# A change to a kernel

A Trainium2 kernel in Tile. Each change is traced through the code before it is run; then its result is given, and at the end why.

## The inputs

From the reference program:

~~~python
D_MODEL = 1024
BATCH = 1
SEQ = 512
DEPTH = 2
CTX_LEN = 256
GRID_W = 64
HEAD_DIM = 64
A_HEADS = 8
A_KV_HEADS = 2
A_WINDOW = 128
A_BLOCK = 128
B_HEADS = 8
NA_KH = 8
NA_KW = 16
NA_QCOLS = 16
NA_BAND = 32
C_HEADS = 4
C_DK = 128
C_DV = 128
D_HEADS = 4
D_DK = 64
D_DV = 128
D_GATE_RANK = 16
D_GATE_NORM = 16.0
CHUNK = 32
N_BRANCH = 4
D_FF = 4 * D_MODEL
ROPE_BASE = 10000.0
EPS = 1e-6
NEG_INF = -1e30
A_QW = A_HEADS * HEAD_DIM
A_KVW = A_KV_HEADS * HEAD_DIM
B_W = B_HEADS * HEAD_DIM
C_KW = C_HEADS * C_DK
C_VW = C_HEADS * C_DV
D_KW = D_HEADS * D_DK
D_VW = D_HEADS * D_DV
BRANCH_W = 512
IN_NAMES = ('a_q', 'a_k', 'a_v', 'b_q', 'b_k', 'b_v', 'c_q', 'c_f_fwd', 'c_f_bwd', 'c_i', 'c_g',
            'd_q', 'd_k', 'd_v', 'd_gk_fwd', 'd_gk_bwd', 'd_g', 'merge')
IN_SIZES = (A_QW, A_KVW, A_KVW, B_W, B_W, B_W, C_KW, C_KW, C_KW, C_VW, C_VW,
            D_KW, D_KW, D_VW, D_GATE_RANK, D_GATE_RANK, D_VW, N_BRANCH * D_MODEL)
IN_WIDTH = sum(IN_SIZES)
def setup_inputs(seed: int = 0) -> dict:
    key = jax.random.key(seed)
    ks = jax.random.split(key, 20)
    f32 = jnp.float32
    def nrm(k, shape, s):
        return jax.random.normal(k, shape, f32) * s
    return {
        'x': nrm(ks[0], (BATCH, SEQ, D_MODEL), 1.0),
        'c': nrm(ks[1], (BATCH, D_MODEL), 1.0),
        'ctx': nrm(ks[2], (BATCH, CTX_LEN, D_MODEL), 1.0),
        'c_ctx': nrm(ks[3], (D_MODEL,), 1.0),
        'w_mod': nrm(ks[4], (DEPTH, D_MODEL, 6 * D_MODEL), 0.5 * D_MODEL ** -0.5),
        'b_mod': nrm(ks[5], (DEPTH, 6 * D_MODEL), 0.02),
        'norm_gains': 1.0 + nrm(ks[6], (DEPTH, 4, D_MODEL), 0.1),
        'w_in': nrm(ks[7], (DEPTH, D_MODEL, IN_WIDTH), D_MODEL ** -0.5),
        'a_sink': nrm(ks[8], (DEPTH, A_HEADS), 0.5),
        'b_rel_bias': nrm(ks[9], (DEPTH, B_HEADS, 2 * NA_KH - 1, 2 * NA_KW - 1), 0.5),
        'c_lower_bounds': nrm(ks[10], (DEPTH, C_KW), 0.1),
        'c_norm': 1.0 + nrm(ks[11], (DEPTH, C_DV), 0.1),
        'd_gate_up': nrm(ks[12], (DEPTH, 2, D_GATE_RANK, D_KW), D_GATE_RANK ** -0.5),
        'd_gate_bias': nrm(ks[13], (DEPTH, 2, D_KW), 0.1),
        'd_norm': 1.0 + nrm(ks[14], (DEPTH, D_DV), 0.1),
        'w_branch': nrm(ks[15], (DEPTH, N_BRANCH, BRANCH_W, D_MODEL), BRANCH_W ** -0.5),
        'w_out': nrm(ks[16], (DEPTH, D_MODEL, D_MODEL), D_MODEL ** -0.5),
        'w_ff1': nrm(ks[17], (DEPTH, D_MODEL, D_FF), D_MODEL ** -0.5),
        'w_ff2': nrm(ks[18], (DEPTH, D_FF, D_MODEL), D_FF ** -0.5),
    }
def setup_inputs(seed=0):
    import zlib
    import numpy as np
    out = dict(_drawn_inputs(seed))
    spreads = {}
    factors = {'a_sink': 8.0, 'b_rel_bias': 4.307, 'c_lower_bounds': 8.0, 'd_gate_bias': 4.201}
    for name, (base, spread) in spreads.items():
        noise = np.random.default_rng([zlib.crc32(name.encode()), seed]).standard_normal(out[name].shape)
        drawn = base * np.exp(spread * noise) if base else spread * noise
        out[name] = __import__('jax').numpy.asarray(drawn.astype(out[name].dtype))
    for name, factor in factors.items():
        out[name] = (out[name] * factor).astype(out[name].dtype)
    return out
~~~

## The kernel

This version passes the check below. Parts that the changes do not touch are left out, as marked.

~~~python
from contextlib import ExitStack
import numpy as np
import concourse.bass as bass
import concourse.tile as tile
from concourse import mybir
F32 = mybir.dt.float32
F32R = mybir.dt.float32r
BF16 = mybir.dt.bfloat16
U8 = mybir.dt.uint8
AF = mybir.ActivationFunctionType
ALU = mybir.AluOpType
AX = mybir.AxisListType
D = 1024
NLAT = 512
NTOK = 768
# ... lines 16 to 19 left out
_SIZES = dict(a_q=512, a_k=128, a_v=128, b_q=512, b_k=512, b_v=512, c_q=512, c_ff=512, c_fb=512, c_i=512,
              c_g=512, d_q=256, d_k=256, d_v=512, gk_f=16, gk_b=16, d_g=512, merge=4096)
_OFF = {}
_o = 0
for _n, _s in _SIZES.items():
    _OFF[_n] = _o
    _o += _s
HALVES = ((0, 384), (384, 384))
LAT = ((0, 512),)
def run_all(gen):
# ... lines 30 to 36 stand in the diff
        self.pos = self.nsplit = self.ndma = self.freed = 0
        self.raw, self.parts = {}, {}
        self.pool_share = 0.0
        self.credit = 0.0
        self.extra = 0
        self.hold = False
    def dma(self):
        i = self.ndma
        if self.hold:
            t = self.b.u("wr")[:, :1024]
        else:
            t = self.b.w.tile([128, 1024], F32, tag="wr", name=f"wr{i}")
        self.b.nc.sync.dma_start(t, self.wp[i])
        self.raw[i] = t
        self.ndma += 1
    def split(self):
        i = self.nsplit
        nc = self.b.nc
        while self.ndma <= i:
            self.dma()
# ... lines 57 to 62 stand in the diff
        nc.scalar.activation(hi, raw, AF.Copy)
        self.credit += self.pool_share
        if self.credit >= 1.0:
            self.credit -= 1.0
            nc.gpsimd.tensor_tensor(lo, raw, hi.bitcast(F32), op=ALU.subtract)
        else:
            nc.vector.tensor_tensor(lo, raw, hi.bitcast(F32), op=ALU.subtract)
        self.parts[i] = (hi, lo)
        self.nsplit += 1
        while not self.hold and self.ndma < min(self.n, self.nsplit + self.NR):
            self.dma()
    def fill(self):
        while not self.hold and self.nsplit < self.n and self.nsplit - self.freed < self.NH:
            self.split()
# ... lines 77 to 81 left out
    def next(self, spec):
        i = self.pos
        self.specs.append(spec)
        self.pos += 1
        if self.nsplit <= i:
            self.split()
        self.fill()
        return self.parts.pop(i)
    def done(self, n=1):
        self.freed += n
class Builder:
# ... lines 93 to 96 left out
        self.side = []
        self.bank = 0
    def nm(self, s):
        self.uid += 1
        return f"{s}_{self.uid}"
    def u(self, name, dt=F32):
        return self.p.tile([128, 1536], dt, tag="u", name=self.nm(name))
    def v(self, name, dt=F32):
        return self.p.tile([128, 1024], dt, tag="v", name=self.nm(name))
    def small(self, shape, name, dt=F32):
        return self.sm.tile(shape, dt, tag="sm", name=self.nm(name))
    def t5(self, name):
        return self.p.tile([128, 512], F32, tag="t", name=self.nm(name))
    def psd(self, name="pd"):
        return self.pd.tile([128, 512], F32, tag="d", name=self.nm(name))
    def pss(self, name="ps"):
        return self.psS.tile([128, 1024], F32, tag="S", name=self.nm(name))
# ... lines 114 to 116 left out
        for _ in range(n):
# ... lines 118 to 123 left out
    def drain(self, left=0):
        while len(self.side) > left:
            run_all(self.side.pop(0))
# ... lines 127 to 129 left out
    def load(self, name, shape, src, after=None):
        t = self.cp.tile(shape, F32, name=name)
        if after is not None:
            self.nc.gpsimd.tensor_copy(t[(slice(None),) + (slice(0, 1),) * (len(shape) - 1)].rearrange(
                "p a b -> p (a b)") if len(shape) == 3 else t[:, 0:1], after)
        self.nc.gpsimd.dma_start(t, src)
        return t
    def consts_first(self):
        nc, a, cp = self.nc, self.a, self.cp
        self.ident = self.load("ident", [128, 128], a["ident"])
        self.ngT = self.load("ngT", [128, 4, 8], a["ngT"])
        self.bmod = self.load("bmod", [128, 2, 6, 8], a["bmod"])
        self.gbias = self.load("gbias", [128, 2, 4], a["gbias"])
        self.mhalf = cp.tile([128, 8], F32, name="mhalf")
        nc.gpsimd.memset(self.mhalf, -0.5)
        self.ones = cp.tile([128, 128], F32, name="ones")
        nc.gpsimd.memset(self.ones, 1.0)
    def consts(self):
        nc, a, cp, load = self.nc, self.a, self.cp, self.load
        after = self.mods[:, 1, 7, 0:1]
        self.gain = load("gain", [128, 4], a["gain"], after)
        lm = self.v("lmask")
        nc.gpsimd.tensor_copy(lm[:, 0:1], after)
        nc.gpsimd.dma_start(lm.rearrange("p (b t) -> p b t", b=8), a["lmask"])
# ... lines 154 to 161 stand in the diff
        self.amask = cp.tile([128, 256], BF16, name="amaskb")
        self.identb = cp.tile([128, 128], BF16, name="identb")
        nc.vector.tensor_copy(self.amask, am[:, :256])
        nc.vector.tensor_copy(self.identb, self.ident)
        lb = cp.tile([128, 6, 4], F32, name="lb")
        c0, c1 = self.clb[:, 0, :], self.clb[:, 1, :]
        nc.vector.tensor_tensor(lb[:, 0], c0, c1, op=ALU.max)
        nc.vector.tensor_tensor(lb[:, 1], c0, lb[:, 0], op=ALU.subtract)
        nc.vector.tensor_tensor(lb[:, 2], c1, lb[:, 0], op=ALU.subtract)
        nc.scalar.activation(lb[:, 1:3], lb[:, 1:3], AF.Exp)
        nc.vector.tensor_tensor(lb[:, 0], lb[:, 1], lb[:, 2], op=ALU.add)
        nc.vector.reciprocal(lb[:, 0], lb[:, 0])
        nc.vector.tensor_tensor(lb[:, 1], lb[:, 1], lb[:, 0], op=ALU.mult)
        nc.vector.tensor_tensor(lb[:, 2], lb[:, 2], lb[:, 0], op=ALU.mult)
        nc.vector.tensor_tensor(lb[:, 3], lb[:, 1], lb[:, 2], op=ALU.add)
        nc.vector.tensor_tensor(lb[:, 4], lb[:, 3], lb[:, 1], op=ALU.subtract)
# ... lines 178 to 183 left out
    def mod_end(self, l, g, nw, mods, k=slice(None)):
# ... lines 185 to 195 left out
        t = self.w.tile([128, 1024], F32, tag="wr", name=self.nm("wm"))
        self.nc.sync.dma_start(t, self.a["wmT"][l * 4 + (0, 1, None, 2, 3)[g], k])
        return t
    def mod_feature(self, groups, mods):
        nc = self.nc
        cb = [self.v("cb") for _ in range(max(n for _, _, n in groups))]
        for w, c in enumerate(cb):
            nc.sync.dma_start(c, self.cdram[w].partition_broadcast(128))
        junk = self.v("mj")
        jobs = [(l, g, nw, k) for l, g, nw in groups for k in range(8)]
        ts = [self.wmT(*jobs[0][:2], 0)]
        yield
        for i, (l, g, nw, k) in enumerate(jobs):
            if i + 1 < len(jobs):
                ts.append(self.wmT(*jobs[i + 1][:2], jobs[i + 1][3]))
            self.mod_dot(ts.pop(0), cb[:nw], mods[:, g, k], junk)
            if k == 7:
                self.mod_end(l, g, nw, mods)
            yield
    def mod_gate(self, l, g, nw, out):
        nc = self.nc
        acc = [self.v("macc") for _ in range(nw)]
# ... lines 218 to 223 left out
            t = self.w.tile([128, 1024], F32, tag="wr", name=self.nm("wm"))
# ... lines 225 to 235 left out
        for _ in range(4):
# ... lines 237 to 246 left out
    def start(self):
        nc, cp, a = self.nc, self.cp, self.a
# ... lines 249 to 270 left out
        src = self.x_src(0, 0)
# ... lines 272 to 298 left out
        def first(k):
# ... lines 300 to 308 left out
            hs = []
            for w, (t0, t1) in enumerate(((0, NLAT), (NLAT, NTOK))):
                h = self.t5("h0")[:, :t1 - t0]
                nc.scalar.activation(h, px[:, t0:t1], AF.Identity, scale=self.mods[:, 1, k, w:w + 1],
                                     bias=self.mods[:, 0, k, w:w + 1])
# ... lines 314 to 322 left out
    def rstd(self, ss, n, scale, eng=None):
# ... lines 324 to 328 left out
    def norm_h(self, x, t, hT, sc, sh, urgent):
# ... lines 330 to 332 left out
        nc.scalar.activation(xn, x, AF.Square, accum_out=ss[:, 0:1])
# ... lines 334 to 336 left out
        ps = self.pss("xT")
# ... lines 338 to 340 left out
        for k in range(8):
            if k % 2:
                nc.scalar.activation(h[:, k * 128:(k + 1) * 128], ps[:, k * 128:(k + 1) * 128], AF.Identity,
                                     scale=sc[:, k:k + 1], bias=sh[:, k:k + 1])
# ... lines 345 to 348 left out
        hi, lo = hT[0][:, :, t * 128:(t + 1) * 128], hT[1][:, :, t * 128:(t + 1) * 128]
        nc.scalar.activation(hi, h3, AF.Copy)
        (nc.vector if urgent else nc.gpsimd).tensor_tensor(lo, h3, hi.bitcast(F32), op=ALU.subtract)
        yield
    def new_hT(self):
        return (self.hp.tile([128, 8, NTOK], F32R, tag="hh", name=self.nm("hTh")),
                self.hp.tile([128, 8, NTOK], F32R, tag="hl", name=self.nm("hTl")))
    def mm3(self, ps, whi, wlo, hhi, hlo, nk, M, t0, n, brk=True):
        nc = self.nc
        tot = 3 * nk
        i = 0
        for w, h in ((whi, hlo), (wlo, hhi), (whi, hhi)):
            for k in range(nk):
                nc.tensor.matmul(ps[:M, :n], w(k)[:, :M], h(k, t0, n), start=(i == 0), stop=(i == tot - 1))
                i += 1
                if brk and i == tot // 2:
                    yield
    def proj(self, l, *items):
        W = self.W
        hh, hl = self.hT
        ws = {}
        for r in range(max(len(it[1]) for it in items)):
            for i, (cols, halves, evac, M) in enumerate(items):
                if r >= len(halves):
                    continue
                if r == 0:
                    ws[i] = [w.rearrange("p (k c) -> p k c", k=8) for w in W.next(("in", l, tuple(cols)))]
                hi3, lo3 = ws[i]
                t0, n = halves[r]
                ps = self.psd()
                yield from self.mm3(ps, lambda k: hi3[:, k], lambda k: lo3[:, k],
                                    lambda k, t, m: hh[:, k, t:t + m], lambda k, t, m: hl[:, k, t:t + m], 8, M, t0, n)
                evac(ps, t0, n)
                if r == len(halves) - 1:
                    W.done()
                yield
    def proj_first(self, l, *items):
        nc, W = self.nc, self.W
        hh, hl = self.hT
        W.hold, W.pool_share = True, 0.5
        ws = [[w.rearrange("p (k c) -> p k c", k=8) for w in W.next(("in", l, tuple(it[0])))] for it in items]
        ps2 = self.pss("pd2")
        ps = [self.psd(), self.psd(), self.psd(), ps2[:, :512], ps2[:, 512:], self.psq()]
        jobs = [(i, t0, n) for i, it in enumerate(items) for t0, n in it[1]]
        self.first(0)
        for k in range(8):
            if k < 7:
                self.first(k + 1)
            for (i, t0, n), p in zip(jobs, ps):
                M = items[i][3]
# ... lines 399 to 402 left out
        for (i, t0, n), p in zip(jobs, ps):
            items[i][2](p, t0, n)
        W.done(len(items))
        W.hold, W.pool_share = False, 1.0
        yield
    def ev_copy(self, dst, scale=1.0):
        def f(ps, t0, n):
            self.nc.scalar.activation(dst[:, t0:t0 + n], ps[:, :n], AF.Copy, scale=scale)
        return f
    def ev_silu(self, dst):
        def f(ps, t0, n):
            self.nc.scalar.activation(dst[:, t0:t0 + n], ps[:, :n], AF.Sigmoid)
            self.nc.vector.tensor_tensor(dst[:, t0:t0 + n], dst[:, t0:t0 + n], ps[:, :n], op=ALU.mult)
        return f
    def ev_perm(self, dst, scale=1.0):
        def f(ps, t0, n):
            nl = min(n, NLAT - t0)
            o = dst[:, :NLAT].rearrange("p (c r) -> p r c", r=8)[:, t0 // 64:(t0 + nl) // 64, :]
            self.nc.scalar.activation(o, ps[:, :nl].rearrange("p (r c) -> p r c", c=64), AF.Copy, scale=scale)
            if nl < n:
                self.nc.scalar.activation(dst[:, NLAT:NLAT + n - nl], ps[:, nl:n], AF.Copy, scale=scale)
        return f
# ... lines 425 to 434 left out
    def rec(self, l, R, ys):
# ... lines 436 to 439 left out
        QP = self.u("QP")
# ... lines 441 to 454 left out
        for lev in range(8):
# ... lines 456 to 473 left out
            if lev:
                qa, ka = self.comb_ap(QP, b, 0, nout), self.comb_ap(KR, b, 0, 6)
# ... lines 476 to 479 left out
                src = pt[:, :2 * pn].rearrange("p (x m e) -> p x m e", x=2, e=2)
# ... lines 481 to 515 left out
        for hh, (r0, dk, zs) in enumerate(heads):
            ps = self.pss("o")
            rows = slice(r0, r0 + dk)
# ... lines 519 to 546 left out
    def halves(self, l, ctx):
        return HALVES if (l == 0 or ctx) else LAT
    def cols(self, name, c0, n=128):
        o = _OFF[name] + c0
        return range(o, o + n)
    def d_gates(self, l, first):
        nc = self.nc
        z = self.u("zgk")
        gup = z[:, NTOK:NTOK + 256]
        nc.sync.dma_start(gup[:48], self.a["gup"][l])
        cols = list(self.cols("gk_f", 0, 16)) + [-1] * 16 + list(self.cols("gk_b", 0, 16)) + [-1] * 80
        def ev(ps, t0, n):
            nc.scalar.activation(z[:48, t0:t0 + n], ps[:48, :n], AF.Copy)
        yield from (self.proj if l else self.proj_first)(l, (cols, HALVES, ev, 48), *first)
        self.dF = [self.u(f"F{p}") for p in range(2)]
        self.side.append(self.d_decays(l, z, self.dF))
    def d_decays(self, l, z, Fs):
# ... lines 564 to 566 left out
        for p in range(2):
            for x in range(2):
                j = 1 - x
                for t0, n in HALVES:
# ... lines 571 to 573 left out
                    nc.scalar.activation(Fs[p][:, x * NTOK + t0:x * NTOK + t0 + n], ps[:, :n], AF.Identity,
                                         bias=self.gbias[:, l, j * 2 + p:j * 2 + p + 1])
# ... lines 576 to 583 left out
        for p in range(2):
            nc.scalar.activation(Fs[p], Fs[p], AF.Exp, scale=1.0 / 16)
        yield
    def d_pair(self, l, p, ys):
        nc = self.nc
        KR, qk = self.u("KR"), self.u("qk")
        q, ksum = qk[:, :NTOK], qk[:, NTOK:]
        zs = [self.u(f"zs{i}") for i in range(2)]
        def ev_k(ps, t0, n):
            nc.scalar.activation(KR[:, t0:t0 + n], ps[:, :n], AF.Copy)
            nc.vector.tensor_copy(KR[:, NTOK + t0:NTOK + t0 + n], KR[:, t0:t0 + n])
            nc.scalar.activation(ksum[:, t0:t0 + n], ps[:, :n], AF.Copy, scale=2.0)
        few = self.halves(l, False)
        if l:
            few = ((0, 256), (256, 256))
        items = [(self.cols("d_k", p * 128), HALVES, ev_k, 128),
                 (self.cols("d_q", p * 128), few, self.ev_copy(q, 0.125), 128)]
# ... lines 601 to 612 stand in the diff
                                     self.ev_silu(zs[i][:, NTOK:]), 128))
        R = dict(KR=KR, F=self.dF[p], q=q, ksum=ksum, heads=[(0, 64, zs[0]), (64, 64, zs[1])],
                 gain=self.gain[:, l * 2 + 1:l * 2 + 2])
        self.side.append(self.rec(l, R, ys))
    def c_head(self, l, h, ys):
        nc = self.nc
        KR, F, qk, zs = self.u("KR"), self.u("F"), self.u("qk"), self.u("zs")
        q, ksum = qk[:, :NTOK], qk[:, NTOK:]
        lb, om = self.lb[:, h:h + 1], self.omlb[:, h:h + 1]
        def ev_f(fx, kx):
            def f(ps, t0, n):
                fd = F[:, fx * NTOK + t0:fx * NTOK + t0 + n]
                kd = KR[:, kx * NTOK + t0:kx * NTOK + t0 + n]
                nc.scalar.activation(fd, ps[:, :n], AF.Sigmoid)
                nc.scalar.activation(kd, ps[:, :n], AF.Sigmoid, scale=-1.0)
                if l:
                    nc.vector.tensor_scalar(fd, fd, om, lb, op0=ALU.mult, op1=ALU.add)
                    nc.vector.tensor_scalar(kd, kd, om, None, op0=ALU.mult)
            return f
        yield from self.proj(l, (self.cols("c_ff", h * 128), HALVES, ev_f(1, 0), 128))
        yield from self.proj(l, (self.cols("c_fb", h * 128), HALVES, ev_f(0, 1), 128))
        nq = NTOK if l == 0 else NLAT
        nc.gpsimd.tensor_tensor(ksum[:, :nq], KR[:, :nq], KR[:, NTOK:NTOK + nq], op=ALU.add)
        yield from self.proj(l, (self.cols("c_i", h * 128), HALVES, self.ev_copy(zs), 128))
        yield from self.proj(l, (self.cols("c_q", h * 128), self.halves(l, False), self.ev_silu(q), 128))
# ... lines 638 to 663 stand in the diff
        for j in range(nb):
            nc.tensor.transpose(pt[:, j * 128:(j + 1) * 128], P[:, j * 128:(j + 1) * 128], self.ident)
        PTs = self.v("PT")
        h = (nb // 2) * 128
# ... lines 668 to 674 stand in the diff
            nc.tensor.transpose(ps[:, t * 128:(t + 1) * 128], v[:, t * 128:(t + 1) * 128], self.ident)
        nc.scalar.activation(v, ps[:, :NTOK], AF.Copy)
        yield
        units = []
        for i in range(4):
            for h in range(8):
                units.append((i, h))
        if l == 0:
# ... lines 683 to 721 stand in the diff
            state[(i, h)] = (self.softmax_tail(P, len(kb), None), kb)
        def pv(i, h):
            PTs, kb = state.pop((i, h))
            g = h // 4
            if h == 0:
                blocks[i][2] = self.psq("aO")
            O = blocks[i][2]
            for j, kk in enumerate(kb):
                nc.tensor.matmul(O[:, h * 64:(h + 1) * 64], PTs[:, j * 128:(j + 1) * 128],
                                 v[:, kk * 128 + g * 64:kk * 128 + g * 64 + 64], start=(j == 0), stop=(j == len(kb) - 1))
            if h == 7:
                fin(i)
        def fin(i):
            nm, ls, O = blocks.pop(i)
# ... lines 736 to 742 stand in the diff
                                    es[:, :, None].to_broadcast([128, 8, 64]), op=ALU.mult)
            done.append((i, y))
        def out(i, y):
            pt = self.pss("ayT")
            for kb in range(4):
                nc.tensor.transpose(pt[:, kb * 128:(kb + 1) * 128], y[:, kb * 128:(kb + 1) * 128], self.ident)
            for kb in range(4):
                nc.scalar.activation(ys[kb][:, i * 128:(i + 1) * 128], pt[:, kb * 128:(kb + 1) * 128], AF.Copy)
        done = []
        n = len(units)
        for s in range(n + 2):
            if s < n:
                qk(*units[s])
# ... lines 756 to 758 left out
            if done:
                out(*done.pop(0))
            if 0 <= s - 2 < n:
                pv(*units[s - 2])
            yield
        if done:
            out(*done.pop(0))
        yield
# ... lines 767 to 779 stand in the diff
        V = self.u("bV")
        for c0, cnt in ((0, 5), (5, 4)):
            ps = self.pss("bvT")
            for i in range(cnt):
                o = self.VOFF[c0 + i]
                nc.tensor.transpose(ps[:, i * 128:(i + 1) * 128], z[:, o:o + 128], self.ident)
            nc.scalar.activation(V[:, c0 * 128:(c0 + cnt) * 128], ps[:, :cnt * 128], AF.Copy)
        yield
        nm = self.small([128, 12], "bnm")
        ls = self.small([128, 12], "bl")
        nm3, ls3 = (t.rearrange("p (j h) -> p j h", h=2) for t in (nm, ls))
        units = [(h, jj) for jj in range(3 if l == 0 else 2) for h in range(2)]
# ... lines 792 to 813 stand in the diff
            v3 = ps.rearrange("p (i c) -> p i c", i=2)[:, :, :w]
            nc.vector.tensor_reduce(nm3[:, 2 * jj:2 * jj + 2, h], v3, op=ALU.max, axis=AX.X, negate=True)
            for i in range(2):
                j = 2 * jj + i
                nc.scalar.activation(P[:, i * w:(i + 1) * w], v3[:, i, :], AF.Exp, bias=nm3[:, j, h:h + 1],
                                     accum_out=ls3[:, j, h:h + 1])
            st[(h, jj)] = (P, w // 128)
        def tr(h, jj):
            P, nb = st[(h, jj)]
            st[(h, jj)] = (self.softmax_tail(P, 2 * nb, None), nb)
        def pv(h, jj):
            PTs, nb = st.pop((h, jj))
            if h == 0:
                O[jj] = self.psq("bO")
            for i in range(2):
                j = 2 * jj + i
# ... lines 830 to 857 left out
        done = []
        n = len(units)
        for s in range(n + 2):
# ... lines 861 to 865 left out
            if done:
                out(*done.pop(0))
# ... lines 868 to 870 left out
        if done:
            out(*done.pop(0))
        yield
    def split_y(self, ys, n, scale=None):
        nc = self.nc
        out = []
        for y in ys:
            t = self.u("ysp", F32R)
            nc.scalar.activation(t[:, :n], y[:, :n], AF.Copy)
# ... lines 880 to 924 stand in the diff
            c += rate
            while c >= 1:
                self.step()
                c -= 1
    def layer(self, l):
        nc, W = self.nc, self.W
        ntile = 6 if l == 0 else 4
        n = ntile * 128
        yd = [self.u("yd") for _ in range(2)]
        yd = [yd[i // 2][:, (i % 2) * NTOK:(i % 2 + 1) * NTOK] for i in range(4)]
        W.pool_share = 0.0
        self.go(self.d_pair(l, 0, yd[0:2]), 1)
        W.pool_share = 0.5
        self.go(self.d_pair(l, 1, yd[2:4]), 1)
        yc = None
        for h in range(4):
            if h % 2 == 0:
                t = self.u("yc")
                yc = (yc or []) + [t[:, :NTOK], t[:, NTOK:]]
            self.go(self.c_head(l, h, yc[h:h + 1]), 1)
        while len(self.side) > 1:
            self.step()
# ... lines 947 to 969 stand in the diff
        def last(i):
            t = self.u("accsp", F32R)
            nc.scalar.activation(t[:, :n], acc[i][:, :n], AF.Copy, scale=0.5)
            nc.vector.scalar_tensor_tensor(t[:, NTOK:NTOK + n], acc[i][:, :n], 0.5, t[:, :n].bitcast(F32),
# ... lines 974 to 984 stand in the diff
            return [a["x"][t * 128:(t + 1) * 128, :] for t in range(4)] + \
                   [a["ctx"][t * 128:(t + 1) * 128, :] for t in range(2)]
        t_ = self.xdram[l * 2 + stage - 1]
        return [t_[t * 128:(t + 1) * 128, :] for t in range(6)]
    def w_out(self, l, accsp, ntile, G):
        nc, W = self.nc, self.W
        src = self.x_src(l, 0)
        dst = self.x_src(l, 1)
        y0 = [self.u("y0") for _ in range((ntile + 2) // 3)]
        ss = self.small([128, 12], "wss")
        hT = None
        for half in range(2):
            ws = []
            for i in range(4):
                ws.append(W.next(("out", l, half, 2 * i)))
            ws = [(hi.rearrange("p (k c) -> p k c", k=2), lo.rearrange("p (k c) -> p k c", k=2)) for hi, lo in ws]
# ... lines 1001 to 1030 left out
        self.drain()
# ... lines 1032 to 1046 left out
    def ff1(self, l, pieces, halves):
        nc, W = self.nc, self.W
        hh, hl = self.hT
        ws, gts = {}, {}
        for t0, m in halves:
# ... lines 1052 to 1068 left out
    def mlp(self, l, ntile):
        nc, W = self.nc, self.W
        nw = 2 if l == 0 else 1
        y2 = [self.u("y2") for _ in range(ntile)]
        NB = FF // 128
        src, dst = self.x_src(l, 1), (self.x_src(1, 0) if l == 0 else None)
        ss = self.small([128, 12], "mss")
        G = []
        groups = [(2 * i, 2) for i in range(NB // 2 - 2)] + [(NB - 4, 4)]
        gts = {}
        def up(lo, n, halves=self.halves(l, False)):
# ... lines 1080 to 1083 left out
        def down(lo, n, first, last):
# ... lines 1085 to 1089 left out
            for t in range(ntile):
# ... lines 1091 to 1104 left out
                else:
# ... lines 1106 to 1109 left out
                    for h in range(2):
                        c = slice(h * 512, (h + 1) * 512)
                        nc.vector.tensor_tensor(d[:, c], d[:, c], ps[:, c], op=ALU.add)
                        nc.scalar.activation(xt[:, 1024:], d[:, c], AF.Square,
                                             accum_out=ss[:, 2 * t + h:2 * t + h + 1])
# ... lines 1115 to 1130 left out
        for i, (lo, n) in enumerate(groups):
            last = i == len(groups) - 1
            if not last and i:
                self.go(up(*groups[i + 1]), 0.45)
            if last:
                self.drain()
                run_all(down(lo, n, False, True))
            else:
                self.go(down(lo, n, i == 0, False), 0.45)
        self.drain()
    def build(self):
        tc, nc, a = self.tc, self.nc, self.a
        with ExitStack() as es:
            def pool(name, bufs, **kw):
                return es.enter_context(tc.tile_pool(name=name, bufs=bufs, **kw))
            PS = dict(space=bass.MemoryType.PSUM)
            self.pd = pool("pd", 3, **PS)
            self.psS = pool("psS", 2, **PS)
# ... lines 1149 to 1159 stand in the diff
            self.cdram = dr.tile([2, D], F32, name="cdram")
            self.start()
            for l in range(DEPTH):
                self.layer(l)
            assert self.W.pos == self.W.n, (self.W.pos, self.W.n)
class Pools:
    def __init__(self, es, tc, bufs):
        self.pools = {k: es.enter_context(tc.tile_pool(name="p" + k, bufs=n)) for k, n in bufs.items()}
    def tile(self, shape, dt, tag, name):
        return self.pools[tag].tile(shape, dt, tag=tag, name=name)
def _pack(specs, inp):
# ... lines 1171 to 1173 left out
    for i, s in enumerate(specs):
        kind, l = s[0], s[1]
        if kind == "in":
            cols = s[2]
            dst = out[i].reshape(128, 8, 128)
# ... lines 1179 to 1201 left out
def _consts():
# ... lines 1203 to 1217 left out
    ar = ((tok // 64).astype(f)[:, None] * inv).astype(f)
# ... lines 1219 to 1221 left out
    rope = np.stack([np.concatenate([cos, cos], 0), np.concatenate([sin, sin], 0)], 1)
# ... lines 1223 to 1292 left out
~~~

## The check

Each version is built for the chip and then run in the instruction-level simulator with its race detector on. The run must end, and the outputs must be finite and agree with the reference within bounds. A version can fail by a data race, a semaphore race, a deadlock, NaN or inf, wrong values, a read of memory that it has not written, or a refusal by the build. The simulator fills memory that was never written with NaN and refuses most reads of bytes that still belong to an earlier tile. Tile gives a tile its slot at its first write; tiles of one tag take their slots in the order in which the code first writes them, while other ready work may be reordered; a deadlock over slots is found when the kernel is built.

## Change 1, to the kernel above

~~~diff
--- before.py
+++ after.py
@@ -30,7 +30,7 @@
     for _ in gen:
         pass
 class Weights:
-    NR, NH = 2, 4
+    NR, NH = 2, 3
     def __init__(self, b, wp, n):
         self.b, self.wp, self.n = b, wp, n
         self.specs = []
@@ -57,6 +57,8 @@
         raw = self.raw.pop(i)
         if self.extra < 0:
             hi, lo = self.b.v("wh", F32R), self.b.v("wl", F32R)
+        elif self.NH == 4 and i % 4 == 3:
+            hi, lo = self.b.u("wh", F32R)[:, :1024], self.b.u("wl", F32R)[:, :1024]
         else:
             hi = self.b.w.tile([128, 1024], F32R, tag="wh", name=f"wh{i}")
             lo = self.b.w.tile([128, 1024], F32R, tag="wl", name=f"wl{i}")
@@ -154,8 +156,9 @@
         self.lmask = cp.tile([128, 8, 128], U8, name="lmask8")
         nc.vector.tensor_copy(self.lmask, lm.rearrange("p (b t) -> p b t", b=8))
         self.clb = load("clb", [128, 2, 4], a["clb"], after)
-        self.rope = load("rope", [128, 2, 512], a["rope"], after)
         self.sink = load("sink", [128, 2, 8], a["sink"].partition_broadcast(128), after)
+        self.nsink = cp.tile([128, 2, 8], F32, name="nsink")
+        nc.gpsimd.tensor_scalar(self.nsink, self.sink, -1.0, None, op0=ALU.mult)
         am = self.t5("amask")
         nc.gpsimd.tensor_copy(am[:, 0:1], after)
         nc.gpsimd.dma_start(am[:, :256], a["amask"])
@@ -601,12 +604,10 @@
         for i in range(2):
             items.append((self.cols("d_v", (2 * p + i) * 128), HALVES, self.ev_copy(zs[i]), 128))
         if p == 0:
-            m = 3 if l else 2
-            yield from self.d_gates(l, items[:m])
+            yield from self.d_gates(l, items[:2])
         else:
-            m = 3
-            yield from self.proj(l, *items[:m])
-        for it in items[m:]:
+            yield from self.proj(l, *items[:2])
+        for it in items[2:]:
             yield from self.proj(l, it)
         for i in range(2):
             yield from self.proj(l, (self.cols("d_g", (2 * p + i) * 128), self.halves(l, False),
@@ -638,26 +639,41 @@
         yield from self.proj(l, (self.cols("c_g", h * 128), self.halves(l, False), self.ev_silu(zs[:, NTOK:]), 128))
         R = dict(KR=KR, F=F, q=q, ksum=ksum, heads=[(0, 128, zs)], gain=self.gain[:, l * 2:l * 2 + 1])
         self.side.append(self.rec(l, R, ys))
-    def rope_block(self, z):
+    def rope_block(self, z, rope):
         nc = self.nc
         t = self.t5("rs")
         nc.vector.stream_shuffle(t, z[:, :NLAT], [(i + 16) % 32 for i in range(32)])
-        nc.gpsimd.tensor_tensor(t, t, self.rope[:, 1], op=ALU.mult)
-        nc.vector.tensor_tensor(z[:, :NLAT], z[:, :NLAT], self.rope[:, 0], op=ALU.mult)
+        nc.gpsimd.tensor_tensor(t, t, rope[:, 512:], op=ALU.mult)
+        nc.vector.tensor_tensor(z[:, :NLAT], z[:, :NLAT], rope[:, :512], op=ALU.mult)
         nc.vector.tensor_tensor(z[:, :NLAT], z[:, :NLAT], t, op=ALU.add)
+    def dup(self, src, kh, kl, h, sl, dst=None):
+        nc = self.nc
+        rows = slice(64 * h, 64 * h + 64)
+        for r in (h, 1 - h):
+            nc.scalar.activation(kh[64 * r:64 * r + 64, sl] if dst is None else dst(kh, r), src[rows], AF.Copy)
+        hi = kh[rows, sl] if dst is None else dst(kh, h)
+        for r in (h, 1 - h):
+            nc.vector.tensor_tensor(kl[64 * r:64 * r + 64, sl] if dst is None else dst(kl, r), src[rows],
+                                    hi.bitcast(F32), op=ALU.subtract)
     def a_proj(self, l, ys):
-        kv = self.u("akv")
-        k, v = kv[:, :NTOK], kv[:, NTOK:]
-        qs = [self.u("aq") for _ in range(2)]
-        q = [qs[i // 2][:, (i % 2) * NTOK:(i % 2 + 1) * NTOK] for i in range(4)]
+        nc = self.nc
+        rope = self.v("rope")
+        nc.sync.dma_start(rope, self.a["rope"])
+        kh, kl = self.u("akh", F32R), self.u("akl", F32R)
+        v = self.u("av")[:, :NTOK]
+        qs = [self.u("aq").rearrange("p (i t) -> p i t", i=2) for _ in range(2)]
+        k = self.v("ak")[:, :NTOK]
         yield from self.proj(l, (self.cols("a_k", 0), HALVES, self.ev_copy(k), 128))
-        self.rope_block(k)
+        self.rope_block(k, rope)
+        for g in range(2):
+            self.dup(k, kh, kl, g, slice(g * NTOK, (g + 1) * NTOK))
         yield from self.proj(l, (self.cols("a_v", 0), HALVES, self.ev_copy(v), 128))
         for i in range(4):
             cols = list(self.cols("a_q", i * 64, 64)) + list(self.cols("a_q", (i + 4) * 64, 64))
-            yield from self.proj(l, (cols, self.halves(l, False), self.ev_copy(q[i], 0.125), 128))
-            self.rope_block(q[i])
-        self.side.append(self.a_att(l, q, k, v, ys))
+            q = qs[i // 2][:, i % 2]
+            yield from self.proj(l, (cols, self.halves(l, False), self.ev_copy(q, 0.125), 128))
+            self.rope_block(q, rope)
+        self.side.append(self.a_att(l, qs, kh, kl, v, ys))
     def softmax_tail(self, P, nb, ev):
         nc = self.nc
         pt = self.pss("pT")
@@ -668,7 +684,7 @@
         nc.vector.tensor_copy(PTs[:, :h], pt[:, :h])
         nc.scalar.activation(PTs[:, h:nb * 128], pt[:, h:nb * 128], AF.Copy)
         return PTs
-    def a_att(self, l, q, k, v, ys):
+    def a_att(self, l, qs, kh, kl, v, ys):
         nc = self.nc
         ps = self.pss("avT")
         for t in range(6):
@@ -683,39 +699,59 @@
             for i in (4, 5):
                 for h in range(0, 8):
                     units.append((i, h))
-        state = {}
-        blocks = {}
+        state, blocks, stacks = {}, {}, {}
+        def stack(i, g):
+            S = self.p.tile([128, 512], F32R, tag="t", name=self.nm("aq"))
+            a, b = slice(64 * g, 64 * g + 64), slice(64 - 64 * g, 128 - 64 * g)
+            c = slice(i * 128, (i + 1) * 128)
+            for x in range(2):
+                S3 = S[:, x * 256:(x + 1) * 256].rearrange("p (i t) -> p i t", i=2)
+                nc.scalar.activation(S3[a], qs[x][a, :, c], AF.Copy)
+                nc.gpsimd.tensor_tensor(S3[b], qs[x][a, :, c], S3[a].bitcast(F32), op=ALU.subtract)
+            stacks[(i, g)] = S
         def qk(i, h):
-            g, rows = h // 4, slice(64 * (h // 4), 64 * (h // 4) + 64)
-            qa = q[h % 4][rows, i * 128:(i + 1) * 128]
+            g = h // 4
+            if h % 4 == 0:
+                stack(i, g)
+            qa = stacks[(i, g)][:, (h % 4) * 128:(h % 4 + 1) * 128]
             ps = self.pss("aS")
+            if h == 0:
+                blocks[i] = [self.small([128, 8], "anegm"), self.small([128, 16], "al"), None]
+            nm, ls, _ = blocks[i]
+            ctx = slice(g * NTOK + NLAT, (g + 1) * NTOK)
             if i >= 4:
-                nc.tensor.matmul(ps[:, :256], qa, k[rows, NLAT:NTOK], start=True, stop=True)
+                parts = [(ctx, 0, [])]
                 kb = [4, 5]
             else:
                 a, b = max(i - 1, 0), min(i + 1, 3)
                 kb = list(range(a, b + 1)) + [4, 5]
-                o = 0
-                for j, kk in enumerate(kb):
-                    side = None
-                    if kk == i - 1:
-                        side = 0
-                    elif kk == i + 1 and kk < 4:
-                        side = 1
-                    c = slice(j * 128, (j + 1) * 128)
-                    nc.tensor.matmul(ps[:, c], qa, k[rows, kk * 128:(kk + 1) * 128], start=True, stop=side is None)
-                    if side is not None:
-                        nc.tensor.matmul(ps[:, c], self.identb, self.amask[:, side * 128:(side + 1) * 128],
-                                         start=False, stop=True)
+                edges = [((kk - a) * 128, s_) for s_, kk in ((0, i - 1), (1, i + 1)) if 0 <= kk < 4]
+                parts = [(slice(g * NTOK + a * 128, g * NTOK + (b + 1) * 128), 0, edges), (ctx, 512, [])]
+            for sl, o, edges in parts:
+                n = sl.stop - sl.start
+                nc.tensor.matmul(ps[:, o:o + n], qa, kl[:, sl], start=True, stop=False)
+                for e, s_ in edges:
+                    nc.tensor.matmul(ps[:, o + e:o + e + 128], self.identb, self.amask[:, s_ * 128:(s_ + 1) * 128],
+                                     start=False, stop=False)
+                nc.tensor.matmul(ps[:, o:o + n], qa, kh[:, sl], start=False, stop=True)
             n = len(kb) * 128
-            if h == 0:
-                blocks[i] = [self.small([128, 8], "anegm"), self.small([128, 8], "al"), None]
-            nm, ls, _ = blocks[i]
-            nc.vector.tensor_reduce(nm[:, h:h + 1], ps[:, :n], op=ALU.max, axis=AX.X)
-            nc.vector.tensor_scalar(nm[:, h:h + 1], nm[:, h:h + 1], self.sink[:, l, h:h + 1], -1.0,
-                                    op0=ALU.max, op1=ALU.mult)
             P = self.v("aP")
-            nc.scalar.activation(P[:, :n], ps[:, :n], AF.Exp, bias=nm[:, h:h + 1], accum_out=ls[:, h:h + 1])
+            hs, sk = slice(h, h + 1), self.nsink[:, l, h:h + 1]
+            if n == 640:
+                views = [(ps[:, :384], P[:, :384]), (ps[:, 512:768], P[:, 384:640])]
+                r = self.small([128, 2], "ar")
+                for x, (sv, _) in enumerate(views):
+                    nc.vector.tensor_reduce(r[:, x:x + 1], sv, op=ALU.max, axis=AX.X, negate=True)
+                nc.vector.scalar_tensor_tensor(nm[:, hs], r[:, 0:1], sk, r[:, 1:2], op0=ALU.min, op1=ALU.min)
+            else:
+                w = n // 2 if n == 256 else 512
+                sv = ps[:, :256] if n == 256 else ps.rearrange("p (x c) -> p x c", x=2)[:, :, :256]
+                pv_ = P[:, :n] if n == 256 else P[:, :n].rearrange("p (x c) -> p x c", x=2)
+                views = [(sv, pv_)]
+                nc.vector.tensor_reduce(nm[:, hs], sv, op=ALU.max, axis=AX.X if n == 256 else AX.XY, negate=True)
+                nc.vector.tensor_scalar(nm[:, hs], nm[:, hs], sk, None, op0=ALU.min)
+            for x, (sv, pv_) in enumerate(views):
+                nc.scalar.activation(pv_, sv, AF.Exp, bias=nm[:, hs], accum_out=ls[:, 8 * x + h:8 * x + h + 1])
             state[(i, h)] = (P, kb)
         def tr(i, h):
             P, kb = state[(i, h)]
@@ -736,7 +772,8 @@
             es = self.small([128, 8], "aes")
             nc.vector.tensor_tensor(es, nm, self.sink[:, l], op=ALU.add)
             nc.scalar.activation(es, es, AF.Exp)
-            nc.vector.tensor_tensor(es, es, ls, op=ALU.add)
+            for x in range(2 if i in (1, 2) else 1):
+                nc.vector.tensor_tensor(es, es, ls[:, 8 * x:8 * x + 8], op=ALU.add)
             nc.vector.reciprocal(es, es)
             y = self.t5("ay")
             nc.vector.tensor_tensor(y.rearrange("p (h d) -> p h d", h=8), O.rearrange("p (h d) -> p h d", h=8),
@@ -767,13 +804,34 @@
     VOFF = (0, 64, 128, 192, 256, 320, 384, 512, 640)
     WIN = (0, 64, 192, 256)
     def b_proj(self, l, p, ys):
-        qk, zv = self.u("bqk"), self.u("bzv")
-        q, k, z = qk[:, :NTOK], qk[:, NTOK:], zv[:, :NTOK]
+        nc = self.nc
+        z = self.u("bzv")[:, :NTOK]
+        kh, kl, S = self.u("bkh", F32R), self.u("bkl", F32R), self.u("bq", F32R)
+        def split(f):
+            def ev(ps, t0, n):
+                nl = min(n, NLAT - t0)
+                def lat(t, h, r):
+                    d = t[64 * r:64 * r + 64, h * NTOK:h * NTOK + NLAT].rearrange("p (c r) -> p r c", r=8)
+                    return d[:, t0 // 64:(t0 + nl) // 64, :]
+                f(ps[:, :nl].rearrange("p (r c) -> p r c", c=64), lat)
+                if nl < n:
+                    f(ps[:, nl:n], lambda t, h, r: t[64 * r:64 * r + 64, h * NTOK + NLAT:(h + 1) * NTOK])
+            return ev
+        def ev_k(src, dst):
+            for h in range(2):
+                self.dup(src, kh, kl, h, None, lambda t, r: dst(t, h, r))
+        def ev_q(src, dst):
+            for h in range(2):
+                rows = slice(64 * h, 64 * h + 64)
+                hi = dst(S, h, h)
+                nc.scalar.activation(hi, src[rows], AF.Copy, scale=0.125)
+                nc.vector.scalar_tensor_tensor(dst(S, h, 1 - h), src[rows], 0.125, hi.bitcast(F32),
+                                               op0=ALU.mult, op1=ALU.subtract)
         yield from self.proj(l, (self.cols("b_v", p * 128), HALVES, self.ev_perm(z), 128))
-        yield from self.proj(l, (self.cols("b_k", p * 128), HALVES, self.ev_perm(k), 128))
-        yield from self.proj(l, (self.cols("b_q", p * 128), self.halves(l, False), self.ev_perm(q, 0.125), 128))
-        self.side.append(self.b_att(l, p, q, k, z, ys[p]))
-    def b_att(self, l, p, q, k, z, y):
+        yield from self.proj(l, (self.cols("b_k", p * 128), HALVES, split(ev_k), 128))
+        yield from self.proj(l, (self.cols("b_q", p * 128), self.halves(l, False), split(ev_q), 128))
+        self.side.append(self.b_att(l, p, S, kh, kl, z, ys[p]))
+    def b_att(self, l, p, S, kh, kl, z, y):
         nc = self.nc
         tab = self.u("btab")
         nc.sync.dma_start(tab.rearrange("p (h c) -> p h c", h=2), self.a["btab"][l, p])
@@ -792,22 +850,20 @@
         st = {}
         O = {}
         def qk(h, jj):
-            rows = slice(64 * h, 64 * h + 64)
+            o = h * NTOK
             ps = self.pss("bS")
             P = self.v("bP")
-            if jj == 2:
-                w = 256
-                for i in range(2):
-                    nc.tensor.matmul(ps[:, i * 512:i * 512 + 256], q[rows, NLAT + i * 128:NLAT + (i + 1) * 128],
-                                     k[rows, NLAT:NTOK], start=True, stop=True)
-            else:
-                w = 512
-                for i in range(2):
-                    j = 2 * jj + i
-                    qa = q[rows, j * 128:(j + 1) * 128]
-                    nc.tensor.matmul(ps[:, i * 512:i * 512 + 256], qa, k[rows, self.WIN[j]:self.WIN[j] + 256],
-                                     start=True, stop=True)
-                    nc.tensor.matmul(ps[:, i * 512 + 256:i * 512 + 512], qa, k[rows, NLAT:NTOK], start=True, stop=True)
+            ctx = slice(o + NLAT, o + NTOK)
+            w = 256 if jj == 2 else 512
+            for i in range(2):
+                j = 2 * jj + i
+                qa = S[:, o + j * 128:o + (j + 1) * 128]
+                keys = [ctx] if jj == 2 else [slice(o + self.WIN[j], o + self.WIN[j] + 256), ctx]
+                for x, sl in enumerate(keys):
+                    c = slice(i * 512 + x * 256, i * 512 + x * 256 + 256)
+                    nc.tensor.matmul(ps[:, c], qa, kl[:, sl], start=True, stop=False)
+                    nc.tensor.matmul(ps[:, c], qa, kh[:, sl], start=False, stop=True)
+            if jj < 2:
                 loc = ps.rearrange("p (i c) -> p i c", i=2)[:, :, :256]
                 tb = tab[:, h * NTOK + jj * 256:h * NTOK + jj * 256 + 512].rearrange("p (i c) -> p i c", i=2)
                 nc.vector.tensor_tensor(loc, loc, tb, op=ALU.add)
@@ -880,45 +936,50 @@
             nc.vector.tensor_tensor(t[:, NTOK:NTOK + n], y[:, :n], t[:, :n].bitcast(F32), op=ALU.subtract)
             out.append(t)
         return out
-    def merge(self, l, j, ys, acc, n_range, brs, last=None):
+    def gate(self, l, j, n, dst):
         nc, W = self.nc, self.W
         hh, hl = self.hT
-        for n in n_range:
-            gh, gl = W.next(("in", l, tuple(self.cols("merge", j * D + n * 128))))
-            gh, gl = (w.rearrange("p (k c) -> p k c", k=8) for w in (gh, gl))
-            if n % 2 == 0:
-                brs["w"] = None
+        gh, gl = W.next(("in", l, tuple(self.cols("merge", j * D + n * 128))))
+        gh, gl = (w.rearrange("p (k c) -> p k c", k=8) for w in (gh, gl))
+        for i, (t0, m) in enumerate(self.halves(l, False)):
+            ps = self.psd()
+            yield from self.mm3(ps, lambda k: gh[:, k], lambda k: gl[:, k],
+                                lambda k, t, c: hh[:, k, t:t + c], lambda k, t, c: hl[:, k, t:t + c], 8, 128, t0, m)
+            nc.scalar.activation(dst(i, t0, m), ps[:, :m], AF.Tanh, scale=0.5)
+            yield
+        W.done()
+    def branch(self, l, j, n, ys, acc, tiles, brs, last):
+        nc, W = self.nc, self.W
+        e = n % 2
+        if e == 0:
+            bh, bl = W.next(("br", l, j, n))
+            brs["w"] = tuple(w.rearrange("p (n k c) -> p n k c", n=2, k=4) for w in (bh, bl))
+        bh, bl = brs["w"]
+        for (t0, m), t in zip(self.halves(l, False), tiles):
+            ps = self.psd()
+            yield from self.mm3(ps, lambda k: bh[:, e, k], lambda k: bl[:, e, k],
+                                lambda k, t_, c: ys[k][:, t_:t_ + c],
+                                lambda k, t_, c: ys[k][:, NTOK + t_:NTOK + t_ + c], 4, 128, t0, m, brk=False)
+            a = acc[n][:, t0:t0 + m]
+            if j == 3:
+                nc.vector.scalar_tensor_tensor(a, t[:, :m], 1.0, ps[:, :m], op0=ALU.add, op1=ALU.mult)
+            else:
+                nc.vector.scalar_tensor_tensor(t[:, :m], t[:, :m], 1.0, ps[:, :m], op0=ALU.add, op1=ALU.mult)
+                nc.gpsimd.tensor_tensor(a, a, t[:, :m], op=ALU.add)
+            yield
+        if e == 1:
+            W.done()
+        if last is not None:
+            last(n)
+    def merge(self, l, j, ys, acc):
+        brs = {}
+        for n in range(8):
             tiles = []
-            for t0, m in self.halves(l, False):
-                ps = self.psd()
-                yield from self.mm3(ps, lambda k: gh[:, k], lambda k: gl[:, k],
-                                    lambda k, t, c: hh[:, k, t:t + c], lambda k, t, c: hl[:, k, t:t + c], 8, 128, t0, m)
-                t = self.t5("gate")
-                nc.scalar.activation(t[:, :m], ps[:, :m], AF.Tanh, scale=0.5)
-                tiles.append(t)
-                yield
-            W.done()
-            if n % 2 == 0:
-                bh, bl = W.next(("br", l, j, n))
-                brs["w"] = tuple(w.rearrange("p (n k c) -> p n k c", n=2, k=4) for w in (bh, bl))
-            bh, bl = brs["w"]
-            e = n % 2
-            for (t0, m), t in zip(self.halves(l, False), tiles):
-                ps = self.psd()
-                yield from self.mm3(ps, lambda k: bh[:, e, k], lambda k: bl[:, e, k],
-                                    lambda k, t_, c: ys[k][:, t_:t_ + c],
-                                    lambda k, t_, c: ys[k][:, NTOK + t_:NTOK + t_ + c], 4, 128, t0, m, brk=False)
-                a = acc[n][:, t0:t0 + m]
-                if j == 3:
-                    nc.vector.scalar_tensor_tensor(a, t[:, :m], 1.0, ps[:, :m], op0=ALU.add, op1=ALU.mult)
-                else:
-                    nc.vector.scalar_tensor_tensor(t[:, :m], t[:, :m], 1.0, ps[:, :m], op0=ALU.add, op1=ALU.mult)
-                    nc.gpsimd.tensor_tensor(a, a, t[:, :m], op=ALU.add)
-                yield
-            if e == 1:
-                W.done()
-            if last is not None:
-                last(n)
+            def dst(i, t0, m):
+                tiles.append(self.t5("gate"))
+                return tiles[-1][:, :m]
+            yield from self.gate(l, j, n, dst)
+            yield from self.branch(l, j, n, ys, acc, tiles, brs, None)
     def go(self, gen, rate=1):
         c = 0.0
         for _ in gen:
@@ -947,23 +1008,27 @@
         ysd = self.split_y(yd, n)
         accs = [self.u("acc") for _ in range(4)]
         acc = [accs[i // 2][:, (i % 2) * NTOK:(i % 2 + 1) * NTOK] for i in range(8)]
-        nw = 2 if l == 0 else 1
-        if l == 0:
-            self.side.append(self.mod_feature([(0, 3, 2), (0, 4, 2)], self.mods))
-        self.go(self.merge(l, 3, ysd, acc, range(8), {}), 1)
+        self.go(self.merge(l, 3, ysd, acc), 1)
         self.drain()
         ya = [self.u("ya") for _ in range(2)]
         ya = [ya[i // 2][:, (i % 2) * NTOK:(i % 2 + 1) * NTOK] for i in range(4)]
         self.go(self.a_proj(l, ya), 1)
         ysc = self.split_y(yc, n)
-        self.go(self.merge(l, 2, ysc, acc, range(8), {}), 2)
+        self.go(self.merge(l, 2, ysc, acc), 2)
+        self.drain()
+        ysa = self.split_y(ya, n)
+        if l == 0:
+            self.side.append(self.mod_feature([(0, 3, 2), (0, 4, 2)], self.mods))
+        self.go(self.merge(l, 0, ysa, acc), 1)
         self.drain()
         yb = [self.u("yb") for _ in range(2)]
         yb = [yb[i // 2][:, (i % 2) * NTOK:(i % 2 + 1) * NTOK] for i in range(4)]
-        ysa = self.split_y(ya, n)
         for p in range(4):
-            self.go(self.b_proj(l, p, yb), 1)
-            self.go(self.merge(l, 0, ysa, acc, range(2 * p, 2 * p + 2), {}), 1)
+            self.go(self.b_proj(l, p, yb), 2)
+        gates = [self.u("gates") for _ in range(4)]
+        gates = [gates[i // 2][:, (i % 2) * NTOK:(i % 2 + 1) * NTOK] for i in range(8)]
+        for i in range(8):
+            self.go(self.gate(l, 1, i, lambda x, t0, m: gates[i][:, t0:t0 + m]), 1)
         self.drain()
         ysb = self.split_y(yb, n)
         accsp = []
@@ -974,11 +1039,16 @@
                                            op0=ALU.mult, op1=ALU.subtract)
             accsp.append(t)
         G = []
-        self.side.append(self.mod_gate(l, 2, nw, G))
-        self.go(self.merge(l, 1, ysb, acc, range(8), {}, last), 1)
+        self.side.append(self.mod_gate(l, 2, 2 if l == 0 else 1, G))
+        brs = {}
+        for i in range(8):
+            tiles = [gates[i][:, t0:t0 + m] for t0, m in self.halves(l, False)]
+            self.go(self.branch(l, 1, i, ysb, acc, tiles, brs, last), 1)
         self.drain()
+        W.NH = 4
         self.w_out(l, accsp, ntile, G)
         self.mlp(l, ntile)
+        W.NH = 3
     def x_src(self, l, stage):
         a = self.a
         if l == 0 and stage == 0:
@@ -1149,11 +1219,11 @@
             self.pq = pool("pq", 1, **PS)
             self.cp = pool("cp", 1)
             self.hp = pool("hp", 1)
-            self.w = Pools(es, tc, dict(wr=4, wh=4, wl=4))
+            self.w = Pools(es, tc, dict(wr=4, wh=3, wl=3))
             self.sm = pool("sm", 16)
             dr = pool("dr", 1, space=bass.MemoryType.DRAM)
             self.xdram = [dr.tile([NTOK, D], F32, name=f"xd{i}") for i in range(3)]
-            self.p = Pools(es, tc, dict(u=13, v=4, t=4))
+            self.p = Pools(es, tc, dict(u=15, v=4, t=4))
             self.W = Weights(self, a["wp"], self.np_pieces)
             self.mods = self.cp.tile([128, 6, 8, 2], F32, name="mods0")
             self.mods1 = self.cp.tile([128, 6, 8, 2], F32, name="mods1")
~~~

### Trace

1. Hunks in order.
 - `NR, NH = 2, 3` (was 2, 4): window of split weight pieces.
 - `split`: when `self.NH == 4 and i % 4 == 3`, the hi/lo pair goes to tag `u`; otherwise to `wh`/`wl`.
 - `consts`: the resident `rope` goes; `nsink` is added.
 - `d_pair`: two items go into the joint projection.
 - `rope_block`, `dup`, `a_proj`: rope in a `v` tile, split keys `kh`/`kl` in `u`, `qs` in `u`.
 - `a_att`: `stack` tiles in tag `t`, F32R scores in the two banks of `ps`, a min-based negative maximum.
 - `b_proj`, `b_att`: split keys and stacked queries, three `u` tiles.
 - `merge` is cut into `gate` and `branch`; `layer` is reordered, with four `gates` tiles in `u` and `W.NH = 4` around `w_out` and `mlp`.
 - Pools: `wh=3, wl=3`, `u=15`.

2. Space. `u` grows by 2 × 6144 = 12288 bytes per partition. `wh` and `wl` lose 2 × 4096 = 8192, and `rope` loses 4096. The net is 0, plus 64 bytes for `nsink`. The full total cannot be formed from the printed lines; the growth is 64 bytes. Small.

3. `nsink` is written by GpSimd from `self.sink` after its load and read as a [128,1] scalar. With `negate=True`, the reduce gives -max, and `min(-max, -sink)` equals `-max(max, sink)`. This closes.

4. Rope. `rope = self.v("rope")` is [128,1024], and `nc.sync.dma_start(rope, self.a["rope"])` takes a source that the old line loaded into [128, 2, 512]. Both enumerate the same 1024 elements per partition in the same order, and `rope[:, :512]`, `rope[:, 512:]` match the old indices 0 and 1. Is a rank difference refused? `lm` and `tab` are rearranged to 3-D before their DMAs, this one is not. The declaration of the input is left out and the Trainium skill does not say. It stays open as a refusal that is possible.

5. `a_att` scores. `stack` puts q_hi on rows 64g and q_lo on the other 64; `dup` puts k_hi (and k_lo) on both halves. `qa` against `kl` and then `kh` gives (q_hi + q_lo)·(k_lo + k_hi). Block 1: `a=0, b=2`, local keys in columns 0:384 (bank 0), context in 512:768 (bank 1). Each bank opens with one `start=True` and the mask matmuls fall inside the open range, so no second `first_mm` clears bits of an open group; the Trainium skill's PSUM page makes that the danger. Block 0: 256 local columns, 256 context, the view `[:, :, :256]`, n = 512. Blocks 1 and 2 alone write `ls[:, 8:16]`, and `fin` adds x = 1 only for `i in (1, 2)`. This closes.

6. `b_att`: `ps` bank i holds window and context in disjoint columns, and each group ends before the next begins. In `ev_q`, one PSUM input and one SBUF input feed VectorE, within the one-PSUM-input limit. In `dup` for A the two SBUF inputs `src[rows]` and `hi` start on the same partition. This closes.

7. Tag `u` in the A phase. At `split_y(yc, n)`: acc 4, yc 2, kh, kl, av, two qs = 11. ysc 0 and 1 make 13, yc0 goes (12), ysc 2 and 3 make 14, yc1 goes (13). The two `ya` tiles get slots at their first writes in `out`: 15 of 15. It just fits.

8. Tag `u` in the last merge: ysb 4, acc 4, gates 4 = 12 from the printed lines. `last(0)`, `last(1)` make 14; then acc tile 0 and gates tile 0 have had their last read and 12 remain. The peak is 14. While yb is split: acc 4 + gates 4 + yb 2 + ysb up to 4 = 14. This closes.

9. Weight slots in `wh` at NH = 3. Joint projections hold at most three pieces: gates, d_k, d_q. `merge` holds a gate piece and a br piece. Three slots suffice.

10. Question: at the switch to `W.NH = 4`, do the live pieces fit in three `wh` slots plus `u`? Pieces of layer 0, counted by calls of `next`:
 - d: 1 + 6 × 2 = 13
 - c: 5 × 4 = 20, total 33
 - merge 3: 8 + 4 = 12, total 45
 - a: 1 + 1 + 4 = 6, total 51
 - merge 2: 12, total 63
 - merge 0: 12, total 75
 - b: 3 × 4 = 12, total 87
 - eight gates, total 95; four br pieces (95 to 98), total 99.
 The first `("out", ...)` piece is therefore index 99.

11. The window by hand. At `next` of br piece 98, pieces 0 to 97 are done, so `freed = 98`. `fill` runs while `nsplit - freed < 3`, up to `nsplit = 101`. So 98, 99 and 100 are split, all while `NH` is 3. Piece 99 has 99 % 4 = 3, but the branch also asks `self.NH == 4`, so 99 takes a `wh`/`wl` slot and not a `u` tile. Then `W.done()` makes `freed = 99`, and `W.NH = 4` follows.

12. `w_out`, half 0, first `W.next`: i = 99, `fill` runs while `nsplit - 99 < 4` and splits 101 and 102. 101 % 4 = 1 and 102 % 4 = 2, so both ask for `wh` and `wl`. Live in `wh`: 99, 100, 101, 102, four tiles for `wh=3`. Only a piece with i % 4 == 3 that is split after the switch uses `u`, and the next is 103, beyond this group.

13. Can 102 get a slot by a release of 99, 100 or 101? `w_out` collects all four before anything else: `for i in range(4): ws.append(W.next(("out", l, half, 2 * i)))`. Each piece carries two of the eight contraction chunks (`k=2`) for 512 columns, so every output tile needs all four. The matmul lines are left out. On the ordinary order, tile by tile with one PSUM accumulation over the chunks, tile 0 cannot finish without 102, and later tiles need PSUM slots (`pd` has 3, `psS` 2, `pq` 1) that only finished tiles give back. With `ntile = 6` the last tile's reads of 99 wait for those slots, so 99 is not released. 102's first write waits for 99, 99's release waits for 102. A cycle over slots.

14. Could `extra < 0` move a piece into `v`? `extra` starts at 0, and where it changes is left out; no printed line around `w_out` changes it. In layer 1, with 8 out pieces and 64 ff pieces per layer, the first out piece would be 171 + 99 = 270. Then 270 and 271 are prefetched at NH = 3 (271 % 4 = 3 in `wh`), and 272, 273 again ask for `wh`: four once more. The alignment fails in both layers.

15. `gate`/`branch`: the lambda over `gates[i]` is consumed inside the same trip by `go`; `brs` is refreshed at even n; `last` runs after the accumulation into `acc[n]`. Piece order stays self-consistent. This closes.

16. Weighing. The arithmetic of A, B and the merge holds, and `u` fits. The fault met first with good certainty is the slot cycle of steps 11 to 13, independent of schedule since first writes of one tag keep code order. It would be found at build. The unranked rope DMA shape is a weaker possibility of a refusal. The forecast is a deadlock over the `wh`/`wl` slots in `w_out`.

Verdict before the run: it deadlocks (chance of passing: 12 in 100).

### Result

The version deadlocked.

~~~text
DeadlockException: Deadlock detected!
Tile wh102_10340 (needed by I-10342, InstActivation from kernel.py::65) is waiting for a slot of tag 'wh' of pool 'pwh' (bufs=3); all of that tag's slots are held by wh100_10249, wh101_10334, wh99_10175.
Tile wr106_10518 (needed by I-10519, InstDMACopy from kernel.py::49) is waiting for a slot of tag 'wr' of pool 'pwr' (bufs=4); all of that tag's slots are held by wr102_10253, wr103_10338, wr104_10344, wr105_10512.
Tile pd_1144_10427 (needed by I-10428, InstMatmult from kernel.py::1079) is waiting for a slot of tag 'd' of pool 'pd' (bufs=3); all of that tag's slots are held by pd_1141_10346, pd_1142_10373, pd_1143_10400.
If the tiles on a line above must be live at the same time, raise bufs= for their tag or give some of them another tag.
  line 1359, in kernel: nc, specs = _program()
  line 1352, in _program: with tile.TileContext(nc) as tc:
~~~

## Trying a fix

Steps 11 to 14 found it: `wh102` waits while `wh99`, `wh100` and `wh101` fill the three slots, line one's `bufs=3`. Both `% 4 == 3` residues, 99 and 271, are split before the switch. The rest likely follows. A repair needs a residue reached after it: 101 and 273, residue 1.

~~~diff
--- before.py
+++ after.py
@@ -58,5 +58,5 @@
         if self.extra < 0:
             hi, lo = self.b.v("wh", F32R), self.b.v("wl", F32R)
-        elif self.NH == 4 and i % 4 == 3:
+        elif self.NH == 4 and i % 4 == 1:
             hi, lo = self.b.u("wh", F32R)[:, :1024], self.b.u("wl", F32R)[:, :1024]
         else:
~~~

In layer 0 piece 101 moves to `u`, leaving 99, 100 and 102 in `wh`; in layer 1 piece 273 moves, leaving 270, 271 and 272. Every later window of four has one such piece. No space is added. The risk is `u`: eight `accsp`, two `y0` and one pair make 12 of 15, and left-out lines of `w_out` and `mlp` take more. A value or race fault may also have been hidden, so passing is only somewhat likelier than not. Chance of passing: 64 in 100.

The patched version passed the check.

The run confirms that the build ends and the outputs agree; the patched version was not run on a chip. The patch cures the fault: 101 and 273 now go to `u`, and nothing of the change is given up. The one-line patch was tested alone, but the run does not prove the left-out piece counts. The constant 1 fits starts at 99 and 270; a changed piece count could bring the fault back.

## Why change 1 failed

The deciding rule, from the code and the message, is that simultaneously live tiles of a tag must not exceed its slots. `w_out` collects four pieces before using them. Before the change `wh=4, wl=4` gave each its own slot; with three, one of the four must go to another tag. The branch that the change adds for this needs a piece that is split under `NH == 4` and has the chosen remainder.

On a chip. The build stops while the instructions are being ordered, so no program exists and nothing reaches a chip.

The trace in hindsight. The forecast of the trace was right. Steps 11 and 12 decided it. Step 8 overcounts: "yb 2 + ysb up to 4 = 14". The first yb tile is last read by the second ysb tile, so that moment needs at most 4 + 4 + 1 + 4 = 13. Its merge count keeps gates tile 0 too long: `last(1)` reads `acc[1]` after the addition that makes the last read of gates tile 0, so that tile is free before the second `accsp` tile is written. Both counts are within the 15 slots.

Step 13 rested on left-out matmul lines; the waiting pd_1144 with three held pd tiles supports it and names tag `d`. Step 14's doubt over `extra` is settled for layer 0 by wh102 asking pool `pwh`. Its layer 1 count agrees with the pass of the patched version but is not proven by it, and its 64 ff pieces rest partly on left-out lines. Step 4's rope doubt is settled: the patched version keeps that DMA and builds.

To carry over. Where a running index picks which prefetched tile goes to another tag, count the index at the start of each group and the pieces already split before the mode switch, then count the live tiles per tag.
